# A change to a kernel

A Trainium2 kernel in raw Bass. Each change is traced through the code before it is run; then its result is given, and at the end why.

## The inputs

From the reference program:

~~~python
D_MODEL = 1024
BATCH = 1
SEQ = 1024
DEPTH = 1
DEC_BATCH = 8
DEC_SEQ = 8
PAST_LEN = 8192
PAGE_SIZE = 128
MIX_WIDTH = D_MODEL
WIDTH_A = MIX_WIDTH // 2
WIDTH_B = MIX_WIDTH - WIDTH_A
CHUNK = 128
HEADS_A = 8
HEAD_DIM_A = WIDTH_A // HEADS_A
POOL_WINDOWS = (2, 4, 8, 16)
POOL_GROUPS = len(POOL_WINDOWS)
POOL_GROUP_DIM = WIDTH_B // POOL_GROUPS
POOL_HIST = max(POOL_WINDOWS) - 1
PROJ_WIDTH = 2 * WIDTH_A + WIDTH_B
N_MEM = 256
X_HEADS = 4
X_HEAD_DIM = D_MODEL // X_HEADS
N_EXPERT_GROUPS = 4
EXPERTS_PER_GROUP = 4
N_EXPERTS = N_EXPERT_GROUPS * EXPERTS_PER_GROUP
TOP_K_INNER = 2
D_EXPERT = D_MODEL // 4
EPS = 1e-6
kernel_name = "hymba_gmlp_pool_hmoe_step"
~~~

The reference program's inputs, by name, type and shape:

~~~text
x_prompt: float32 [1, 1024, 1024]
x_sample: float32 [8, 8, 1024]
cache_mem_k: float32 [1, 8, 256, 4, 256]
cache_mem_v: float32 [1, 8, 256, 4, 256]
state_pool: float32 [1, 8, 15, 512]
mem_prompt: float32 [1, 256, 1024]
g_mix: float32 [1, 1024]
w_in: float32 [1, 1024, 1536]
g_v: float32 [1, 512]
w_s: float32 [1, 8, 128, 128]
b_s: float32 [1, 8, 128]
w_pool: float32 [1, 4, 128, 128]
s_pool: float32 [1, 512]
w_out: float32 [1, 1024, 1024]
g_mem: float32 [1024]
g_xattn: float32 [1, 1024]
w_xq: float32 [1, 1024, 1024]
w_xk: float32 [1, 1024, 1024]
w_xv: float32 [1, 1024, 1024]
w_xo: float32 [1, 1024, 1024]
g_ffn: float32 [1, 1024]
w_group: float32 [1, 1024, 4]
b_group: float32 [1, 4]
w_router: float32 [1, 1024, 16]
b_router: float32 [1, 16]
w_gate: float32 [1, 16, 1024, 256]
w_up: float32 [1, 16, 1024, 256]
w_down: float32 [1, 16, 256, 1024]
g_final: float32 [1024]
~~~

## The kernel

This version passes the check below. Parts that the changes do not touch are left out, as marked.

~~~python
from contextlib import ExitStack
import numpy as np
import concourse.bass as bass
from concourse import mybir
F32 = mybir.dt.float32
I32 = mybir.dt.int32
BF16 = mybir.dt.bfloat16
F32R = mybir.dt.float32r
ALU = mybir.AluOpType
ACT = mybir.ActivationFunctionType
AX_X = mybir.AxisListType.X
ds = bass.ds
P = 128
# ... lines 14 to 31 left out
FE = 256
FC = FE // P
EPS = 1e-6
PAIRS = 2 * (SEQ + ROWS_S)
NTILE = (PAIRS + NE * (P - 1)) // P
MIN_TILES = -(-PAIRS // P)
ESZ = KC * 2 * FE + FC * D
# ... lines 39 to 78 left out
def memory_block(nc, io, keep):
    with ExitStack() as ctx:
        sem = Sems(nc, keep["all"], "m")
        sb = lambda n, s, d=F32: ctx.enter_context(nc.sbuf_tensor("m_" + n, s, d))
# ... lines 83 to 90 left out
        ps, ident, nhalf = keep["ps"], keep["ident"], keep["nhalf"]
# ... lines 92 to 114 left out
        def _(pool):
            pool.memset(ident[:, :], 0.0).then_inc(id_ok, 1)
            pool.memset(nhalf[:, :], -0.5).then_inc(id_ok, 1)
            pool.wait_ge(id_ok, 2)
            pool.affine_select(out=ident[:, :], in_=ident[:, :], compare_op=ALU.not_equal, fill=1.0, base=0,
# ... lines 120 to 128 left out
        def _(act):
# ... lines 130 to 134 left out
            for h in range(2):
                for m in range(MC):
                    act.wait_ge(k_ps, MC * h + m + 1)
                    act.copy(knat[:, m, h * 512:(h + 1) * 512], ps[:, 2 + 2 * m + h, :]).then_inc(kn_ok, 1)
            for m in range(MC):
                for h in range(2):
                    act.wait_ge(v_ps, 2 * m + h + 1)
                    bank = (6, 7, 2, 3)[2 * m + h]
                    act.copy(keep["V"][:, m, h * 512:(h + 1) * 512], ps[:, bank, :]).then_inc(vn_ok, 1)
# ... lines 144 to 158 left out
        def _(pe):
            pe.wait_ge(id_ok, 3)
            for m in range(MC):
# ... lines 162 to 164 left out
                for c in range(KC):
                    last = pe.transpose(ps[:, c // 4, c % 4 * P:(c % 4 + 1) * P], xs[:, m, c * P:(c + 1) * P], ident[:, :])
# ... lines 167 to 184 left out
            for m in range(MC):
                if m:
                    pe.wait_ge(kT_ok, m)
                for c in range(KC):
                    last = pe.transpose(ps[:, 4 + c // 4, c % 4 * P:(c % 4 + 1) * P], knat[:, m, c * P:(c + 1) * P],
                                        ident[:, :])
                last.then_inc(kT_ps, 1)
def mixing_buffers(nc, ctx, io, keep):
    sb = lambda n, s: keep.update({n: ctx.enter_context(nc.sbuf_tensor("a_" + n, s, F32))})
# ... lines 194 to 215 left out
def mixing_block(nc, io, keep, x1_dram):
    with ExitStack() as ctx:
        sem = Sems(nc, keep["all"], "a")
        sb = lambda n, s, d=F32: ctx.enter_context(nc.sbuf_tensor("a_" + n, s, d))
        w_in, ps, ident, nhalf = keep["w_in"], keep["ps"], keep["ident"], keep["nhalf"]
# ... lines 221 to 235 left out
        (mask_ok, sq_ok, mean_ok, r_ok, xs_ok, tr_ps, hT_ok, v_ps, z_ps, u_ps, vg_ok, vsq_ok, vmean_ok, vr_ok, vn_ok, z_ok,
         u_ok, pool_ps, mix_ps, poolT_ok, a_ok, y_ps, aT_ps, y_ok, aT_ok, out_ps, x1_ok, out_st) = (
            sem(n) for n in ("mask_ok", "sq_ok", "mean_ok", "r_ok", "xs_ok", "tr_ps", "hT_ok", "v_ps", "z_ps", "u_ps",
                             "vg_ok", "vsq_ok", "vmean_ok", "vr_ok", "vn_ok", "z_ok", "u_ok", "pool_ps", "mix_ps",
                             "poolT_ok", "a_ok", "y_ps", "aT_ps", "y_ok", "aT_ok", "out_ps", "x1_ok", "out_st"))
# ... lines 241 to 309 left out
        def _(act):
# ... lines 311 to 320 left out
            def step(s, like):
                if like >= 1:
# ... lines 323 to 325 left out
                    act.copy(poolT[:, :], ps[:, 6, :]).then_inc(poolT_ok, 1)
# ... lines 327 to 337 left out
                if like >= 1:
                    act.wait_ge(aT_ps, s)
                    if like >= 2:
                        act.wait_ge(out_ps, 2 * s - 2)
                    act.copy(catT[:, 0:KC // 2, :], ps[:, 5, :].rearrange("p (c t) -> p c t", t=P)).then_inc(aT_ok, 1)
# ... lines 343 to 349 left out
        def _(dve):
# ... lines 351 to 365 left out
            def step(s, like):
                if like >= 1:
                    dve.wait_ge(mix_ps, s)
                    dve.wait_ge(u_ok, s)
                    if like >= 2:
                        dve.wait_ge(aT_ps, s - 1)
# ... lines 372 to 407 left out
        def _(pe):
            def turn(t, like):
# ... lines 410 to 412 left out
                for c in range(KC):
                    last = pe.transpose(ps[:, c // 4, c % 4 * P:(c % 4 + 1) * P], xs[:, like % 2, c * P:(c + 1) * P],
                                        ident[:, :])
# ... lines 416 to 447 left out
            def turn_mixed(t, like):
# ... lines 449 to 454 left out
                for c in range(WA // P):
                    last = pe.transpose(ps[:, 5, c * P:(c + 1) * P], a[:, c * P:(c + 1) * P], ident[:, :])
                last.then_inc(aT_ps, 1)
            def out(t, like):
                pe.wait_ge(aT_ok, t + 1)
# ... lines 460 to 533 left out
def attention_block(nc, io, keep, x1_dram, y_dram):
# ... lines 535 to 537 left out
    with ExitStack() as ctx:
        sem = Sems(nc, keep["all"], "t")
        sb = lambda n, s, d=F32: ctx.enter_context(nc.sbuf_tensor("t_" + n, s, d))
        w_q, KT, V, X, ps, ident, nhalf = (keep[n] for n in ("wkq", "KT", "V", "x", "ps", "ident", "nhalf"))
# ... lines 542 to 607 left out
        def _(act):
# ... lines 609 to 624 left out
            for op, n, rot in plan:
# ... lines 626 to 629 left out
                elif kind == "qs":
                    act.wait_ge(done["qs"], n)
                    act.copy(E[0:ROWS_S, 0, op[1] * 512:(op[1] + 1) * 512], bank[0:ROWS_S, :]).then_inc(rot_ok[rot % 2], 1)
                elif kind == "qst":
                    act.wait_ge(done["qst"], 1)
                    act.wait_ge(zero_ok, 1)
                    for b in range(NB):
                        own = slice(b * NL, (b + 1) * NL)
                        last = act.copy(qSm[:, :, b, own], bank.rearrange("p (c t) -> p c t", t=ROWS_S)[:, :, own])
                    last.then_inc(rot_ok[rot % 2], 1)
                elif kind == "q":
# ... lines 641 to 643 left out
                    act.copy(qT[:, 2 * op[2]:2 * op[2] + 2, :], bank.rearrange("p (c t) -> p c t", t=PAIR)).then_inc(
                        rot_ok[rot % 2], 1)
                elif kind == "kv" and op[1] >= NB:
                    act.wait_ge(done["kv"], n)
                    b = op[1] - NB
                    act.copy(oS[:, :, b * NL:(b + 1) * NL], bank[:, 0:64].rearrange("p (c r) -> p c r", r=NL)).then_inc(
# ... lines 650 to 658 left out
                elif kind == "tps":
                    act.wait_ge(done["tps"], 1)
                    act.copy(pS[:, :, :], bank.rearrange("p (i r) -> p i r", r=ROWS_S)).then_inc(rot_ok[rot % 2], 1)
# ... lines 662 to 725 left out
        def _(pe):
            for op, n, rot in plan:
# ... lines 728 to 736 left out
                if kind == "th":
                    pe.wait_ge(xs_ok, op[1] + 1)
                    for c in range(KC):
                        last = pe.transpose(ps[:, c // 4, c % 4 * P:(c % 4 + 1) * P], xs[:, c * P:(c + 1) * P], ident[:, :])
                elif kind == "tp":
                    pe.wait_ge(p_ok, 2 * op[1] + op[2] + 1)
                    for c in range(KC):
                        last = pe.transpose(ps[:, c // 4, c % 4 * P:(c % 4 + 1) * P], E[:, op[2], c * P:(c + 1) * P],
                                            ident[:, :])
# ... lines 746 to 751 left out
                elif kind == "qst":
                    read_out(pe, lambda o: o[0] == "qs")
                    for c in range(KC):
                        last = pe.transpose(bank[:, c * ROWS_S:(c + 1) * ROWS_S], E[0:ROWS_S, 0, c * P:(c + 1) * P],
                                            ident[0:ROWS_S, 0:ROWS_S])
# ... lines 757 to 812 left out
                elif kind == "tps":
                    pe.wait_ge(ES_ok, 1)
                    for c in range(KC):
                        last = pe.transpose(bank[:, c * ROWS_S:(c + 1) * ROWS_S], ES[:, c * P:(c + 1) * P],
                                            ident[0:ROWS_S, 0:ROWS_S])
# ... lines 818 to 825 left out
    def sb(name, shape):
        nonlocal top
        top -= -(-int(np.prod(shape[1:])) * 4 // 64) * 64
        keep[name] = nc.alloc_sbuf_tensor_at("r_" + name, shape, F32, offset=top)
# ... lines 830 to 832 left out
    sb("before", [P, P])
# ... lines 834 to 843 left out
def routing_block(nc, io, keep, h_dram):
    with ExitStack() as ctx:
        sem = Sems(nc, keep["all"], "r")
        sb = lambda n, s, d=F32: ctx.enter_context(nc.sbuf_tensor("r_" + n, s, d))
        X, ps, ident, nhalf = keep["x"], keep["ps"], keep["ident"], keep["nhalf"]
        POS, WT, IDX, TAB = (keep[n] for n in ("pos", "wt", "idx", "tab"))
# ... lines 850 to 853 left out
        gffn, wr, brow, before, cst, tok, c_ld = (keep[n] for n in ("gffn", "wr", "brow", "before", "cst", "tok", "rc_ld"))
# ... lines 855 to 893 left out
        def _(sp):
# ... lines 895 to 901 left out
            for p in range(3):
                sp.dma_start(keep["raw"][:, p, :], io["w_e"][ds(row, P), p * FC * D:(p + 1) * FC * D]).then_inc(
# ... lines 904 to 915 left out
        def _(act):
# ... lines 917 to 920 left out
            def copy_logits(n):
                act.wait_ge(lg_ps, n + 1)
                act.copy(lgT[:, n, :], ps[0:NL2, 2 + n % 3, 0:P]).then_inc(lgT_ok, 1)
            for n in range(AHEAD):
                square(n)
            for n in range(NT):
# ... lines 927 to 931 left out
                act.copy(hT[n % 2][:, :, :], ps[:, BT(n), :].rearrange("p b (c t) -> p (b c) t", t=P)).then_inc(hT_ok, 1)
# ... lines 933 to 941 left out
        def _(pe):
# ... lines 943 to 950 left out
            def turn_logits(n):
                pe.wait_ge(lgT_ok, n + 1)
                pe.transpose(ps[:, 5, n * NL2:(n + 1) * NL2], lgT[:, n, :], ident[0:NL2, 0:NL2]).then_inc(lgt_ps, 1)
            pe.wait_ge(c_ld, 16 * keep["routing_loads"])
            pe.wait_ge(ones_ok, 1)
            for n in range(NT):
# ... lines 957 to 959 left out
                for c in range(KC):
                    last = pe.transpose(ps[:, BT(n).start + c // 4, c % 4 * P:(c % 4 + 1) * P], xs[:, n % XB, c * P:(c + 1) * P],
                                        ident[:, :])
# ... lines 963 to 979 left out
        def _(dve):
# ... lines 981 to 999 left out
            v(d4[:, :, :], GL[:, :, :], bcast(m["gmax"][:, :], 4), ALU.subtract).then_inc(gd_ok, 1)
# ... lines 1001 to 1019 left out
            v(m["dm"][:, :], m["m2"][:, :], m["m1"][:, :], ALU.subtract).then_inc(dm_ok, 1)
# ... lines 1021 to 1033 left out
            dve.memset(run[:, 0, :], 0.0)
            then(dve.tensor_copy(tot[:, :, :], ps[:, 4, 0:NT * NE].rearrange("p (t e) -> p t e", e=NE)))
            for t in range(NT):
                then(v(run[:, t + 1, :], run[:, t, :], tot[:, t, :], ALU.add))
            then(v(rank[:, :, :], run[:, 0:NT, :], ps[:, 3, 0:NT * NE].rearrange("p (t e) -> p t e", e=NE), ALU.add))
            then(v(cmp9[:, :, :], bcast(run[:, NT, :], NTHR), thr.rearrange("p (o n) -> p o n", o=1).to_broadcast(
                [P, NE, NTHR]), ALU.is_gt))
            then(r(tl[:, :], cmp9[:, :, :], AX_X, ALU.add))
            then(dve.tensor_copy(ea[:, :], tl[:, :]))
            src, dst = ea, eb
            for k in (1, 2, 4, 8):
                dve.tensor_copy(dst[:, 0:k], src[:, 0:k])
                then(v(dst[:, k:NE], src[:, k:NE], src[:, 0:NE - k], ALU.add))
                src, dst = dst, src
            end = src
            then(v(base[:, :], end[:, :], tl[:, :], ALU.subtract))
            then(dve.tensor_scalar(used[:, :], end[:, :], 0.0, None, ALU.is_equal))
            then(r(tl0[:, :], used[:, :], AX_X, ALU.add))
            then(dve.tensor_scalar(row0[:, :], tl0[:, :], float(P), None, ALU.mult))
            dve.sem_inc(tab_ok, 1)
            for k in range(2):
                then(v(prod[:, :, :, :].rearrange("p t g e -> p t (g e)"), M[:, k, :, :], rank[:, :, :], ALU.mult))
                then(r(rk[:, k * NT:(k + 1) * NT], prod[:, :, :, :].rearrange("p t g e -> p t (g e)"), AX_X, ALU.add))
                then(v(prod[:, :, :, :].rearrange("p t g e -> p t (g e)"), M[:, k, :, :],
                       base[:, :].rearrange("p (o e) -> p o e", o=1).to_broadcast([P, NT, NE]), ALU.mult))
                then(r(bk[:, k * NT:(k + 1) * NT], prod[:, :, :, :].rearrange("p t g e -> p t (g e)"), AX_X, ALU.add))
            then(v(cmp8[:, :, :], bcast(rk[:, :], NTHR - 1), thr[:, 1:NTHR].rearrange("p (o n) -> p o n", o=1).to_broadcast(
                [P, K2, NTHR - 1]), ALU.is_ge))
            then(r(fl[:, :], cmp8[:, :, :], AX_X, ALU.add))
            dve.scalar_tensor_tensor(out=rr[:, :], in0=fl[:, :], scalar=-float(P), in1=rk[:, :], op0=ALU.mult, op1=ALU.add)
            then(v(tt[:, :], bk[:, :], fl[:, :], ALU.add))
            then(dve.scalar_tensor_tensor(out=pf[:, :], in0=tt[:, :], scalar=float(P), in1=rr[:, :], op0=ALU.mult,
                                          op1=ALU.add))
            then(dve.tensor_copy(POS[:, :], pf[:, :]))
            v(big[:, :, :], bcast(rr[:, :], P), irow.rearrange("p (o n) -> p o n", o=1).to_broadcast([P, K2, P]),
              ALU.is_equal)
            then(v(A[:, :, :], bcast(tt[:, :], NTILE), itile.rearrange("p (o n) -> p o n", o=1).to_broadcast(
                [P, K2, NTILE]), ALU.is_equal))
            for k in range(2):
                last = v(A[:, k * NT:(k + 1) * NT, :], A[:, k * NT:(k + 1) * NT, :], bcast(tok[:, 0, :], NTILE), ALU.mult)
            last.then_inc(AB_ok, 1)
            then(dve.tensor_scalar(used[:, :], tl[:, :], 0.0, None, ALU.is_gt))
            over = lambda x: x.rearrange("p (o e) -> p o e", o=1).to_broadcast([P, NTILE, NE])
            then(v(te[:, :, :], over(base[:, :]), bcast(itile, NE), ALU.is_equal))
            then(v(te[:, :, :], te[:, :, :], over(used[:, :]), ALU.mult))
            then(r(first[:, :], te[:, :, :], AX_X, ALU.add))
            then(v(te[:, :, :], te[:, :, :], over(itile[:, 0:NE]), ALU.mult))
            then(r(tef[:, :], te[:, :, :], AX_X, ALU.add))
            then(dve.tensor_scalar(tef[:, :], tef[:, :], float(P), None, ALU.mult))
            then(dve.tensor_copy(TAB[:, 1, :], tef[:, :]))
            then(v(te[:, :, :], over(base[:, :]), bcast(itile, NE), ALU.is_le))
            then(v(te[:, :, :], te[:, :, :], over(used[:, :]), ALU.mult))
            then(r(started[:, :], te[:, :, :], AX_X, ALU.add))
            then(v(TAB[:, 0, :], started[:, :], first[:, :], ALU.mult))
            then(dve.tensor_scalar(tef[:, :], started[:, :], -1.0, None, ALU.add))
            then(v(tt32[:, :, :], bcast(tef[:, :], NTILE), started[:, :].rearrange("p (o n) -> p o n", o=1).to_broadcast(
                [P, NTILE, NTILE]), ALU.is_gt))
            then(r(tef[:, :], tt32[:, :, :], AX_X, ALU.add))
            then(dve.tensor_scalar(TAB[:, 3, :], tef[:, :], 1.0, None, ALU.add))
            then(v(tef[:, :], end[:, NE - 1:NE].to_broadcast([P, NTILE]), itile, ALU.is_gt))
            then(v(TAB[:, 2, :], started[:, :], tef[:, :], ALU.mult))
            then(r(used[:, 0:2], tef[:, :].rearrange("p (t o) -> p o t", o=2), AX_X, ALU.add))
            then(dve.tensor_scalar(TAB[:, 4, 0:2], used[:, 0:2], 16.0, None, ALU.mult))
            dve.wait_ge(idx_ps, 1)
            dve.tensor_copy(IDX[:, :], ps[:, 5, 0:NTILE])
def split_product(pe, out, pairs):
    for n, ((xh, xl), (wh, wl)) in enumerate(pairs):
        pe.matmul(out, xh, wh, start=(n == 0), stop=False)
        pe.matmul(out, xh, wl, start=False, stop=False)
        last = pe.matmul(out, xl, wh, start=False, stop=(n == len(pairs) - 1))
    return last
def experts_block(nc, io, keep, h_dram, y_dram):
    PIECE = FC * D
    assert 2 * PIECE == KC * 2 * FE
    with ExitStack() as ctx:
        sem = Sems(nc, keep["all"], "e")
        sb = lambda n, s, d=F32: ctx.enter_context(nc.sbuf_tensor("e_" + n, s, d))
        ps, ident, IDX, TAB = (keep[n] for n in ("ps", "ident", "idx", "tab"))
        Wh, Wl = sb("Wh", [P, 2 * ESZ], F32R), sb("Wl", [P, 2 * ESZ], F32R)
        raw, w_ld = keep["raw"], keep["w_ld"]
        xg = sb("xg", [P, 2, D])
        xTh, xTl = ([sb(f"xT{n}{i}", [P, KC, P], F32R) for i in range(2)] for n in "hl")
        aTh, aTl = ([sb(f"aT{n}{i}", [P, FC, P], F32R) for i in range(2)] for n in "hl")
        sg, a = sb("sg", [P, FE]), sb("a", [P, FE])
        y = sb("y", [P, 2, D])
        x_ld, y_st = sem("x_ld", 2), sem("y_st", 2)
        hi_ok, lo_ok = sem("hi_ok", 3), sem("lo_ok", 3)
        tr_ps, xTh_ok, xT_ok, gu_ps, sg_ok, a_ok, aT_ps, aTh_ok, aT_ok, dn_ps, y_ok = (
            sem(n) for n in ("tr_ps", "xTh_ok", "xT_ok", "gu_ps", "sg_ok", "a_ok", "aT_ps", "aTh_ok", "aT_ok", "dn_ps",
                             "y_ok"))
        block = ctx.enter_context(nc.Block())
        def starts(eng, j):
            return eng.value_load(TAB[0:1, 0, ds(j, 1)], min_val=0, max_val=NE)
        def started(eng, j):
            return eng.value_load(TAB[0:1, 2, ds(j, 1)], min_val=0, max_val=NE)
        def buffer(n):
            return (n + 1) % 2 * ESZ
        def tile_steps(eng, emit):
            def unless_empty(s, like):
                with eng.If(started(eng, s - 1) >= 1):
                    emit(s, like)
            for s in range(4):
                emit(s, s)
            for lo, hi, each in ((4, MIN_TILES - 1, emit), (MIN_TILES - 1, NTILE - 2, unless_empty)):
                with eng.Fori(0, (hi - lo) // 2) as i:
                    for u in range(2):
                        each(2 * i + (lo + u), 4 + u)
            for s in range(NTILE - 2, NTILE + 1):
                unless_empty(s, s)
        @block.sync
        def _(sp):
            with sp.Fori(1, NTILE) as j:
                n = starts(sp, j)
                with sp.If(n >= 1):
                    row = sp.value_load(TAB[0:1, 1, ds(j, 1)], min_val=0, max_val=(NE - 1) * P)
                    for p, at in ((0, 0), (1, PIECE), (2, 2 * PIECE)):
                        sp.wait_ge(lo_ok[p], n)
                        sp.dma_start(raw[:, p, :], io["w_e"][ds(row, P), at:at + PIECE]).then_inc(w_ld[p], 16)
        @block.gpsimd
        def _(pool):
            def fetch(j):
                if j >= 2:
                    pool.wait_ge(tr_ps, j - 1)
                pool.indirect_dma_start(xg[:, j % 2, :], None, h_dram[:, :],
                                        bass.IndirectOffsetOnAxis(ap=IDX[:, j:j + 1], axis=0)).then_inc(x_ld[j % 2], 16)
            for j in range(NTILE):
                if j < MIN_TILES + 2:
                    fetch(j)
                else:
                    with pool.If(started(pool, j - 2) >= 1):
                        fetch(j)
        @block.scalar
        def _(act):
            def round_piece(j, p):
                n = starts(act, j)
                with act.If(n >= 1):
                    free = act.value_load(TAB[0:1, 3, ds(j, 1)], min_val=1, max_val=NTILE + 1)
                    off = buffer(n)
                    for q in p:
                        act.wait_ge(w_ld[q], 16 * n)
                        if q == 2:
                            act.wait_ge(dn_ps, 2 * free)
                        else:
                            act.wait_ge(gu_ps, free)
                        act.copy(Wh[:, ds(off + q * PIECE, PIECE)], raw[:, q, :]).then_inc(hi_ok[q], 1)
            def round_xT(j, like):
                act.wait_ge(tr_ps, j + 1)
                if like >= 2:
                    act.wait_ge(gu_ps, j)
                act.copy(xTh[like % 2][:, :, :], ps[:, 0:2, :].rearrange("p b (c t) -> p (b c) t", t=P)).then_inc(
                    xTh_ok, 1)
            round_piece(0, (0, 1))
            round_xT(0, 0)
            round_piece(0, (2,))
            round_piece(1, (0, 1))
# ... lines 1189 to 1209 stand in the diff
                    if like >= 3:
                        act.wait_ge(y_st[par], 8 * (s - 1 - par))
                    act.copy(y[:, par, 0:512], ps[:, 4, :]).then_inc(y_ok, 1)
                    act.wait_ge(dn_ps, 2 * (s - 1) + 4)
                    act.copy(y[:, par, 512:D], ps[:, 5, :]).then_inc(y_ok, 1)
                if like + 1 < NTILE:
                    round_piece(s + 1, (2,))
                if like >= 1:
                    act.wait_ge(y_ok, 2 * (s - 1) + 2)
                    act.dma_start(y_dram[ds((s - 1) * P, P), :], y[:, par, :]).then_inc(y_st[par], 16)
            tile_steps(act, step)
            stores = [act.value_load(TAB[0:1, 4, par:par + 1], min_val=16, max_val=8 * NTILE) for par in range(2)]
            for par in range(2):
                act.wait_ge(y_st[par], stores[par])
            act.copy(sg[0:1, 0:1], ident[0:1, 0:1])
        @block.vector
        def _(dve):
            def rest_of_piece(j, p):
                n = starts(dve, j)
                with dve.If(n >= 1):
                    off = buffer(n)
                    for q in p:
                        dve.wait_ge(hi_ok[q], n)
                        at = ds(off + q * PIECE, PIECE)
                        dve.tensor_tensor(Wl[:, at], raw[:, q, :], Wh[:, at].bitcast(F32), ALU.subtract).then_inc(
                            lo_ok[q], 1)
            def rest_of_xT(j, like):
                dve.wait_ge(xTh_ok, j + 1)
                dve.tensor_tensor(xTl[like % 2][:, :, :], ps[:, 0:2, :].rearrange("p b (c t) -> p (b c) t", t=P),
                                  xTh[like % 2][:, :, :].bitcast(F32), ALU.subtract).then_inc(xT_ok, 1)
            for q in range(3):
                dve.sem_inc(lo_ok[q], 1)
            rest_of_piece(0, (0, 1))
            rest_of_xT(0, 0)
            rest_of_piece(0, (2,))
            rest_of_piece(1, (0, 1))
# ... lines 1246 to 1264 stand in the diff
        @block.tensor
        def _(pe):
            def turn(j, like):
                pe.wait_ge(x_ld[like % 2], 8 * (j - like % 2) + 16)
                if like >= 1:
                    pe.wait_ge(xT_ok, j)
                for c in range(KC):
                    last = pe.transpose(ps[:, c // 4, c % 4 * P:(c % 4 + 1) * P], xg[:, like % 2, c * P:(c + 1) * P],
                                        ident[:, :])
                last.then_inc(tr_ps, 1)
            def weights(off, at):
                return Wh[:, ds(off + at, 512)], Wl[:, ds(off + at, 512)]
            def gate_up(j, like, n):
                pe.wait_ge(xT_ok, j + 1)
                if like >= 2:
                    pe.wait_ge(a_ok, j - 1)
                pe.wait_ge(lo_ok[0], n + 1)
                pe.wait_ge(lo_ok[1], n + 1)
                off = buffer(n)
                split_product(pe, ps[:, 2 + like % 2, :],
                              [((xTh[like % 2][:, c, :], xTl[like % 2][:, c, :]), weights(off, c * 2 * FE))
                               for c in range(KC)]).then_inc(gu_ps, 1)
            def turn_a(j, like):
                pe.wait_ge(a_ok, j + 1)
                if like >= 1:
                    pe.wait_ge(aT_ok, j)
                for c in range(FC):
                    last = pe.transpose(ps[:, 6, c * P:(c + 1) * P], a[:, c * P:(c + 1) * P], ident[:, :])
                last.then_inc(aT_ps, 1)
            def down(j, like, n):
                pe.wait_ge(aT_ok, j + 1)
                pe.wait_ge(lo_ok[2], n + 1)
                off = buffer(n)
                for h in range(2):
                    if like >= 1:
                        pe.wait_ge(y_ok, 2 * j - 1 + h)
                    split_product(pe, ps[:, 4 + h, :],
                                  [((aTh[like % 2][:, c, :], aTl[like % 2][:, c, :]),
                                    weights(off, KC * 2 * FE + c * D + h * 512)) for c in range(FC)]).then_inc(dn_ps, 1)
            pe.sem_inc(gu_ps, 1)
            pe.sem_inc(dn_ps, 2)
            turn(0, 0)
# ... lines 1307 to 1318 stand in the diff
                step(s, s, last, this)
            for lo, hi in ((4, MIN_TILES - 1), (MIN_TILES - 1, NTILE - 2)):
                with pe.Fori(0, (hi - lo) // 2) as i:
                    s = 2 * i + lo
                    n = [started(pe, s - 1), started(pe, s)]
                    with ExitStack() as maybe:
                        if lo > 4:
                            maybe.enter_context(pe.If(n[0] >= 1))
                        step(s, 4, n[0], n[1])
                        if lo > 4:
                            maybe.enter_context(pe.If(n[1] >= 1))
                        step(s + 1, 5, n[1], started(pe, s + 1))
            for s in range(NTILE - 2, NTILE + 1):
                last = started(pe, s - 1)
                with pe.If(last >= 1):
                    step(s, s, last, started(pe, s) if s < NTILE else None)
def combine_block(nc, io, keep, y_dram):
    with ExitStack() as ctx:
        sem = Sems(nc, keep["all"], "c")
        sb = lambda n, s, d=F32: ctx.enter_context(nc.sbuf_tensor("c_" + n, s, d))
        X, POS, WT, nhalf = (keep[n] for n in ("x", "pos", "wt", "nhalf"))
        NBF = 3
        gf = sb("gf", [P, D])
        o = sb("o", [P, NBF, D])
        yg = sb("yg", [P, NBF, 2, D])
        junk = sb("junk", [P, D], BF16)
        st = sb("st", [P, 4 * NT])
        g_ld, y_ld, o_st = sem("g_ld"), sem("y_ld", NBF), sem("o_st", NBF)
        x0_ok, x_ok, sq_ok, r_ok, o_ok = (sem(n) for n in ("x0_ok", "x_ok", "sq_ok", "r_ok", "o_ok"))
        block = ctx.enter_context(nc.Block())
        @block.sync
        def _(sp):
            sp.dma_start(gf[:, :], io["g_final"].to_broadcast([P, D])).then_inc(g_ld, 16)
            for t in range(NT):
                sp.wait_ge(o_ok, t + 1)
                if t < TS:
                    sp.dma_start(io["y_p"][t * P:(t + 1) * P, :], o[:, t % NBF, :]).then_inc(o_st[t % NBF], 16)
                else:
                    sp.dma_start(io["y_s"], o[0:ROWS_S, t % NBF, :]).then_inc(o_st[t % NBF], 16)
            for b in range(NBF):
                sp.wait_ge(o_st[b], 16 * len(range(b, NT, NBF)))
        @block.gpsimd
        def _(pool):
            def fetch(t):
                if t >= NBF:
                    pool.wait_ge(x_ok, t - NBF + 1)
                for k in range(2):
                    pool.indirect_dma_start(yg[:, t % NBF, k, :], None, y_dram[:, :],
                                            bass.IndirectOffsetOnAxis(ap=POS[:, k * NT + t:k * NT + t + 1], axis=0)
                                            ).then_inc(y_ld[t % NBF], 16)
            fetch(0)
            fetch(1)
            for n in range(NT):
                if n + 2 < NT:
                    fetch(n + 2)
                pool.wait_ge(sq_ok, n + 1)
                pool.tensor_scalar(st[:, 4 * n + 1:4 * n + 2], st[:, 4 * n:4 * n + 1], 1.0 / D, EPS, ALU.mult,
                                   ALU.add).then_inc(r_ok, 1)
                pool.wait_ge(r_ok, 2 * n + 1)
                pool.tensor_tensor(st[:, 4 * n + 2:4 * n + 3], st[:, 4 * n + 1:4 * n + 2], nhalf[:, :],
                                   ALU.pow).then_inc(r_ok, 1)
        @block.scalar
        def _(act):
            for t in range(NT):
                act.wait_ge(x_ok, t + 1)
                if t:
                    act.wait_ge(sq_ok, t)
                act.activation(junk[:, :], X[:, t, :], ACT.Square, accum_out=st[:, 4 * t:4 * t + 1]).then_inc(sq_ok, 1)
        @block.vector
        def _(dve):
            def add(t):
                for k in range(2):
                    dve.wait_ge(y_ld[t % NBF], 32 * (t // NBF + 1))
                    if k:
                        dve.wait_ge(x0_ok, t + 1)
                    dve.scalar_tensor_tensor(out=X[:, t, :], in0=yg[:, t % NBF, k, :], scalar=WT[:, k, t:t + 1],
                                             in1=X[:, t, :], op0=ALU.mult, op1=ALU.add).then_inc(x_ok if k else x0_ok, 1)
            add(0)
            dve.wait_ge(g_ld, 16)
            for t in range(NT):
# ... lines 1399 to 1405 left out
def build(nc, io):
# ... lines 1407 to 1409 left out
    with ExitStack() as ctx:
        sb = lambda c, n, s, d=F32: c.enter_context(nc.sbuf_tensor(n, s, d))
        keep = {"all": ctx}
        keep["ps"] = ctx.enter_context(nc.psum_tensor("ps", [P, 8, 512], F32))
        keep["ident"] = sb(ctx, "ident", [P, P])
# ... lines 1415 to 1436 left out
        keep["raw"] = sb(ctx, "raw", [P, 3, FC * D])
# ... lines 1438 to 1441 left out
def kernel(**inputs):
# ... lines 1443 to 1494 left out
    gu = np.concatenate([np_in["w_gate"][0], np_in["w_up"][0]], axis=2).reshape(NE, KC, P, 2 * FE).transpose(0, 2, 1, 3)
    dn = np_in["w_down"][0].reshape(NE, FC, P, D).transpose(0, 2, 1, 3)
# ... lines 1497 to 1508 left out
~~~

## The check

Each version is built for the chip and then run in the instruction-level simulator with its race detector on. The run must end, and the outputs must be finite and agree with the reference within bounds. A version can fail by a data race, a semaphore race, a deadlock, NaN or inf, wrong values, a read of memory that it has not written, or a refusal by the build. The simulator fills memory that was never written with NaN and refuses most reads of bytes that still belong to an earlier tile.

## Change 1, to the kernel above

~~~diff
--- before.py
+++ after.py
@@ -1189,21 +1189,19 @@
             def step(s, like):
                 if like + 1 < NTILE:
                     round_xT(s + 1, like + 1)
+                if like >= 1:
+                    act.wait_ge(aT_ps, s)
+                    if like >= 3:
+                        act.wait_ge(dn_ps, 2 * (s - 2) + 2)
+                    act.copy(aTh[(like - 1) % 2][:, :, :], ps[:, 6, 0:FC * P].rearrange("p (c t) -> p c t", t=P)).then_inc(
+                        aTh_ok, 1)
                 if like < NTILE:
                     act.wait_ge(gu_ps, s + 2)
                     if like >= 1:
                         act.wait_ge(a_ok, s)
                     act.activation(sg[:, :], ps[:, 2 + like % 2, 0:FE], ACT.Silu).then_inc(sg_ok, 1)
                 if like + 2 < NTILE:
-                    round_piece(s + 2, (0,))
-                if like < NTILE:
-                    act.wait_ge(aT_ps, s + 1)
-                    if like >= 2:
-                        act.wait_ge(dn_ps, 2 * (s - 1) + 2)
-                    act.copy(aTh[like % 2][:, :, :], ps[:, 6, 0:FC * P].rearrange("p (c t) -> p c t", t=P)).then_inc(
-                        aTh_ok, 1)
-                if like + 2 < NTILE:
-                    round_piece(s + 2, (1,))
+                    round_piece(s + 2, (0, 1))
                 if like >= 1:
                     par = (like - 1) % 2
                     act.wait_ge(dn_ps, 2 * (s - 1) + 3)
@@ -1246,19 +1244,17 @@
             def step(s, like):
                 if like + 1 < NTILE:
                     rest_of_xT(s + 1, like + 1)
+                if like >= 1:
+                    dve.wait_ge(aTh_ok, s)
+                    dve.tensor_tensor(aTl[(like - 1) % 2][:, :, :], ps[:, 6, 0:FC * P].rearrange("p (c t) -> p c t", t=P),
+                                      aTh[(like - 1) % 2][:, :, :].bitcast(F32), ALU.subtract).then_inc(aT_ok, 1)
                 if like < NTILE:
                     dve.wait_ge(sg_ok, s + 1)
                     if like >= 1:
                         dve.wait_ge(aT_ps, s)
                     dve.tensor_tensor(a[:, :], sg[:, :], ps[:, 2 + like % 2, FE:2 * FE], ALU.mult).then_inc(a_ok, 1)
                 if like + 2 < NTILE:
-                    rest_of_piece(s + 2, (0,))
-                if like < NTILE:
-                    dve.wait_ge(aTh_ok, s + 1)
-                    dve.tensor_tensor(aTl[like % 2][:, :, :], ps[:, 6, 0:FC * P].rearrange("p (c t) -> p c t", t=P),
-                                      aTh[like % 2][:, :, :].bitcast(F32), ALU.subtract).then_inc(aT_ok, 1)
-                if like + 2 < NTILE:
-                    rest_of_piece(s + 2, (1,))
+                    rest_of_piece(s + 2, (0, 1))
                 if like + 1 < NTILE:
                     rest_of_piece(s + 1, (2,))
             tile_steps(dve, step)
@@ -1307,12 +1303,12 @@
             def step(s, like, last, this):
                 if like + 1 < NTILE:
                     turn(s + 1, like + 1)
+                if like >= 1:
+                    turn_a(s - 1, like - 1)
                 if like < NTILE:
                     gate_up(s, like, this)
                 if like >= 1:
                     down(s - 1, like - 1, last)
-                if like < NTILE:
-                    turn_a(s, like)
             this = None
             for s in range(4):
                 last, this = this, started(pe, s)
~~~

### Trace

1. The hunks.
- ScalarE `step`: the `aTh` copy out of bank 6 moves from tile s, mid-step, to tile s-1, before the Silu; `round_piece(s + 2, ...)` for pieces 0 and 1 is merged. Touches `aTh`, `sg`, `Wh`, `raw`, bank 6, `aT_ps`, `dn_ps`, `aTh_ok`, `hi_ok`.
- VectorE `step`: the `aTl` subtract moves to tile s-1, before the multiply into `a`; `rest_of_piece` is merged. Touches `aTl`, `a`, `Wl`, bank 6, `aTh_ok`, `aT_ok`, `a_ok`, `lo_ok`.
- TensorE `step`: `turn_a(s, like)` at the end becomes `turn_a(s - 1, like - 1)` before `gate_up`. Touches `a`, banks 2, 3, 6, `a_ok`, `aT_ok`, `aT_ps`.

No buffer, shape or operand form is new, so no space sum is needed.

2. Numbers. ROWS_S = 64 (eight batches of eight rows), PAIRS = 2176, NTILE = (2176 + 16·127)//128 = 32, MIN_TILES = 17. Steps: 0 to 3 unrolled, 4 to 15 in a loop, 16 to 29 guarded, 30 to 32 guarded. In the loops `like` is 4 or 5 with s even or odd, so `(like - 1) % 2` equals (s-1) % 2. Counts: after tile j, `tr_ps`, `xT_ok`, `sg_ok`, `a_ok`, `aT_ps`, `aTh_ok`, `aT_ok` are j+1; `gu_ps` is j+2; `dn_ps` is 2j+3 after half 0 and 2j+4 after half 1 (seeds 1 and 2).

3. Do the engines wait on each other in a cycle? Steps by hand.
- s = 0: TensorE `turn(1)` needs `xT_ok` 1 (prologue), `gate_up(0)` gives `gu_ps` 2. ScalarE `round_xT(1)` needs `tr_ps` 2; Silu(0) needs `gu_ps` 2. VectorE multiply(0) gives `a_ok` 1.
- s = 1: `turn(2)` needs `xT_ok` 2; `turn_a(0)` needs `a_ok` 1, gives `aT_ps` 1. `round_xT(2)` needs `tr_ps` 3, `gu_ps` 2. The `aTh[0]` copy needs `aT_ps` 1; VectorE `aTl[0]` needs `aTh_ok` 1, gives `aT_ok` 1; `down(0)` needs exactly that, and nothing on ScalarE or VectorE before it waits on `down(0)`.
- s = 7: `turn_a(6)` needs `a_ok` 7 (VectorE step 6) and `aT_ok` 6 (VectorE step 6). The copy needs `aT_ps` 7 and `dn_ps` 12 = `down(4)`, TensorE step 5. `down(6)` needs `aT_ok` 7 and `y_ok` 11 + h, from ScalarE step 6.
- s = 32: only `turn_a(31)`, copy, subtract, `down(31)`, `y` copies, store. Every wait points backwards.

4. Bank 6. Writer `turn_a(j)`: `pe.wait_ge(aT_ok, j)` follows the subtract of tile j-1, which followed `dve.wait_ge(aTh_ok, s)` and so the ScalarE copy. The copy waits `aT_ps` s, hung on the last transpose; the Trainium skill, page "PSUM — Partial Sum Buffer", states that matmuls start and complete in program order. The page warns that two readers of one bank collide; VectorE reads only after `aTh_ok`, which keeps them apart.

5. `aTh` and `aTl` slots. The step-s copy overwrites slot (s-1) % 2, last read by `down(s-3)`, which ends at `dn_ps` 2(s-3)+4 = 2s-2. The wait is `2 * (s - 2) + 2` = 2s-2, first at s = 3: 4 = `down(0)`, slot 0. It also covers VectorE's read of `aTh` for tile s-3, since `down(s-3)` waited `aT_ok` s-2. The `aTl` write inherits the order through `aTh_ok`. First writes precede first reads: `down(0)` reads slot 0 after `aT_ok` 1.

6. `a` and `sg`. `turn_a(s-1)` reads `a` after `a_ok` s. Could multiply(s) overwrite it early? `dve.wait_ge(aT_ps, s)` is met only when `turn_a(s-1)` ends. Silu(s) overwrites `sg` after `act.wait_ge(a_ok, s)`, and the multiply reads it after `sg_ok` s+1.

7. Banks 2 and 3. `gate_up(s)` writes bank 2 + s % 2 after `a_ok` s-1, multiply(s-2), which followed Silu(s-2). TensorE has by then even waited `a_ok` s. Silu(s) and multiply(s) share the bank in turn through `sg_ok`. Banks 0, 1 keep `xT_ok`; banks 4, 5 keep `y_ok`.

8. Weight pieces 0 and 1. `free` is `TAB[:, 3]` = 1 + the number of tiles with `started` < n-1, so for expert n it is 1 + the first tile of expert n-1. `gu_ps` ≥ `free` means `gate_up` of the last tile of expert n-2, which shared the buffer. With tile s+2 starting n, that tile is at most s, so `free` ≤ s+2, already waited before Silu(s). Piece 2 of tile s+1: `free` ≤ s+1, `dn_ps` 2s+2 = `down(s-1)`, waited just before as `2 * (s - 1) + 4`. Can the merge block on DMA? `w_ld[q]` 16n needs `sp.wait_ge(lo_ok[p], n)` in order 0, 1, 2. Before piece 0 of expert n, SyncE issued piece 2 of n-1, needing `lo_ok[2]` n-1, piece 2 of expert n-2, first tile at most s, done in step s-1 or the prologue. Pieces 0, 1 of n-1 were done at latest in step s-1. Each `w_ld[q]` has one DMA in flight, gated by `lo_ok[q]`.

9. Guarded tail. Let T tiles be used, 17 ≤ T < 32. Step s runs where `started(s-1)` ≥ 1, so steps reach s = T on all three engines. Step T does `turn_a(T-1)`, copy, subtract and `down(T-1)`: the last real tile is complete. `turn(T+1)` needs fetch T+1, guarded by `started(j - 2)` = tile T-1, so it is issued. The dropped work is `turn_a(T)` with its copy and subtract; the waits that go include `a_ok` T+1, `aT_ok` T, `aT_ps` T+1, `aTh_ok` T+1. The highest remaining waits are `aT_ps` T, `aTh_ok` T, `aT_ok` T, all reached. Multiply(T) still reads bank 2 + T % 2 after `gate_up(T)` and is VectorE's last work, with no engine waiting on `a_ok` T+1; with the first access of these bytes in the next block, the order rests on the end of the block, whose handling is not printed. `combine_block` uses no PSUM.

10. Can a wait be met by a different increment? Each of `aT_ps`, `aTh_ok`, `aT_ok`, `a_ok` has one incrementing site on one engine, and the next increment depends on the waiter: `aT_ps` s+1 needs `aT_ok` s, which needs the copy that waited `aT_ps` s. `dn_ps` 2s-2 is reached only by half 1 of `down(s-3)`.

11. Neighbours on one engine. ScalarE: `xTh` copy, `aTh` copy, Silu into `sg`, with disjoint bytes. VectorE: `xTl`, `aTl`, `a`, also disjoint; each has one PSUM input, and SBUF operands start at partition 0. TensorE: the bank 6 transposes lie between banks 0, 1 and banks 2, 3, so their flags clear no open accumulation group.

12. Weighing. No cycle, race or changed value follows from the printed lines; the same arithmetic runs one step later. The riskiest new access is the `aTh[(like - 1) % 2]` copy over a slot `down(s-3)` reads, closed by `act.wait_ge(dn_ps, 2 * (s - 2) + 2)`. The residual risk is the unwaited last multiply at the block's end. The version should pass.

Verdict before the run: it passes the check (chance of passing: 88 in 100).

### Result

The version failed with a data race.

~~~text
RaceCondition: Single-core race (core 0)
WRITE(e_sg) without proper synchronization with prior op READ(e_sg) which is DVE instruction #419, but this WRITE is only synchronized with DVE instructions through #418.
Prior Instruction I-6095 : DVE TensorTensor wait:S[e_aT_ps]>=R[DVE_tmp_6087] out=[dt.float32@e_a_set:[[256, 128], [1, 256]]] in=[dt.float32@e_sg_set:[[256, 128], [1, 256]], dt.float32@ps_set+1792:[[4096, 128], [1, 256]]] op=AluOpType.mult  update:S[e_a_ok]++1
Current Instruction I-5378 : ACT TensorCopy wait:S[e_y_st1]>=R[Activation_tmp_load_tab_5367] out=[dt.float32@e_sg_set:[[256, 1], [1, 1]]] in=[dt.float32@ident_set:[[128, 1], [1, 1]]] 
~~~

## Trying a fix

VectorE's last multiply, instruction I-6095 (DVE #419), reads `sg`; ScalarE's closing `act.copy(sg[0:1, 0:1], ident[0:1, 0:1])`, I-5378, overwrites its first element with VectorE known only through #418. With T tiles used, step T runs Silu(T) and multiply(T). Before the change, ScalarE's `act.wait_ge(aT_ps, s + 1)` in that step implied `a_ok` T+1, since `turn_a(T)` waited for it. The moved copy waits only `aT_ps` T. The `a_ok` s wait before Silu covers multiply(s-1), and no step T+1 follows when T < 32. The `y_st` waits cover tiles up to T-1. Step 9 saw the unwaited multiply but missed this copy. A repair must order multiply(s) before ScalarE leaves step s. Redirecting the copy would still leave that multiply unwaited, so a late wait is added in `step`.

~~~diff
--- before.py
+++ after.py
@@ -1213,4 +1213,6 @@
                 if like + 1 < NTILE:
                     round_piece(s + 1, (2,))
+                if like < NTILE:
+                    act.wait_ge(a_ok, s + 1)
                 if like >= 1:
                     act.wait_ge(y_ok, 2 * (s - 1) + 2)
~~~

Step T now ends ScalarE's work after `a_ok` T+1, so the closing write follows multiply(T). At T = 32, step 31 has waited for 32. The new risk is a cycle: multiply(s) needs `sg_ok` s+1, `aT_ps` s and VectorE's earlier work, all fed before the wait, and nothing from the store behind it. The next `a_ok` increment needs a later Silu, so the count stays exact. A hidden fault at the block's end remains the main doubt. Chance of passing: 90 in 100.

The patched version passed the check.

The run confirms that the added wait clears the reported race; the patched version was not run on a chip. It adds more order than needed: in steps 1 to 31 the store, and after steps 0 to 29 the next `round_xT`, now also wait for multiply(s), while only the last multiply lacked an order. The moved stages stay. "A repair must order multiply(s)" is too strong: the closing copy could write other bytes. The `a_ok` s wait before Silu is now redundant and could go.

## Why change 1 failed

A write needs a semaphore chain from the earlier read by another engine: the Trainium skill, page "Trainium Architecture — The Big Picture", says engines synchronize only through semaphores. Before the change that chain ran through `turn_a(T)`. By the code a chip's outputs would be unharmed (not run): the copy could alter one element of `a` for tile T, which `turn_a` no longer reads.

On a chip. Only the checker objects to this; by the code and the pages no harm to the result on a chip follows (not run).

The trace in hindsight. Step 9 reached the exposed instruction: the multiply "is VectorE's last work, with no engine waiting on `a_ok` T+1". It listed `aT_ps` T+1 among the dropped waits but never asked what followed that wait on ScalarE. It named only the bank that the multiply reads, put the first access "of these bytes" "in the next block" and left the order to unprinted handling; it did not ask the same of `sg`, which the multiply also reads.

Step 6 named Silu alone as a writer of `sg`; listing every line that names `sg` would have shown the closing copy, inside the same block. Step 12 called the multiply a "residual risk" and still forecast a pass. Its claim that no race "follows from the printed lines" is false: the copy, the multiply and the dropped wait are all printed. The patched version supplies the missing wait inside `step`.

Step 9's bound "T < 32" omits T = 32, which NTILE allows. There step 32 has no multiply, and `act.wait_ge(aT_ps, s)` covers the multiply of tile 31. The counts in steps 3, 5 and 8 recount correctly.

To carry over. When a pipeline stage is moved one step later, list the waits that vanish from the final step and check every access after the loop, dummy copies included, against the last reads and writes that those waits used to cover.
